# A change to a kernel

A Trainium2 kernel in raw Bass. Each change is traced through the code before it is run; then its result is given, and at the end why.

## The inputs

From the reference program:

~~~python
D_MODEL = 1024
BATCH = 1
SEQ = 256
DEPTH = 1
N_MEM = 256
EPS = 1e-6
GLA_HEADS = 4
GLA_DK = D_MODEL // 16
GLA_DV = D_MODEL // 8
GLA_RANK = 16
GLA_GATE_NORMALIZER = 16.0
GLA_CHUNK = 64
MOBA_HEADS = 4
MOBA_DH = D_MODEL // 16
MOBA_BLOCK = 256
MOBA_TOPK = 3
MOBA_QBLOCK = 128
MEM_HEADS = 4
MEM_DH = D_MODEL // 16
GLA_QK_W = GLA_HEADS * GLA_DK
GLA_V_W = GLA_HEADS * GLA_DV
MOBA_W = MOBA_HEADS * MOBA_DH
MEM_W = MEM_HEADS * MEM_DH
D_MIX = GLA_V_W + MOBA_W + MEM_W
IN_SPLITS = (GLA_QK_W, GLA_QK_W, GLA_V_W, GLA_V_W, GLA_RANK, MOBA_W, MOBA_W, MOBA_W, MEM_W)
D_IN = sum(IN_SPLITS)
N_GROUPS = 4
EXPERTS_PER_GROUP = 8
N_EXPERTS = N_GROUPS * EXPERTS_PER_GROUP
MOE_TOPK = 2
MOE_FF = D_MODEL // 2
MOE_BLOCK = 128
DEPTH_2 = 2
HEAD_DIM = 64
N_EVEN = (DEPTH_2 + 1) // 2
N_ODD = DEPTH_2 // 2
A_HEADS = D_MODEL // (4 * HEAD_DIM)
B_HEADS = D_MODEL // (2 * HEAD_DIM)
IDX_HEADS = 8
IDX_DIM = 64
TOPK_MAX = 256
C_HEADS = D_MODEL // HEAD_DIM
C_KV_HEADS = C_HEADS // 4
def setup_inputs(seed=0):
    out = dict(first_inputs(seed))
    for name, value in second_inputs(seed + 1).items():
        if name != "x":
            out[name + "_2"] = value
    return out
def setup_inputs(seed=0):
    import zlib
    import numpy as np
    out = dict(_drawn_inputs(seed))
    spreads = {}
    factors = {'mem_norm_g': 8.0,
     'gla_out_norm_g': 3.13,
     'moba_q_norm_g': 6.432,
     'moba_k_norm_g': 5.605,
     'mem_q_norm_g': 8.0,
     'mem_k_norm_g': 8.0,
     'b_router_group': 8.0,
     'b_router_expert': 3.456,
     'norm_mix_2': 3.986,
     'norm_ffn_2': 7.991,
     'qn_a_2': 8.0,
     'kn_a_2': 8.0,
     'lam_q1_2': 4.741,
     'lam_k1_2': 4.222,
     'lam_q2_2': 8.0,
     'lam_k2_2': 8.0,
     'subln_a_2': 35.774,
     'qn_b_2': 8.0,
     'kn_b_2': 8.0,
     'qn_c_2': 44.858,
     'kn_c_2': 50.283,
     'sinks_c_2': 64.0}
    for name, (base, spread) in spreads.items():
        noise = np.random.default_rng([zlib.crc32(name.encode()), seed]).standard_normal(out[name].shape)
        drawn = base * np.exp(spread * noise) if base else spread * noise
        out[name] = jnp.asarray(drawn.astype(out[name].dtype))
    for name, factor in factors.items():
        out[name] = (out[name] * factor).astype(out[name].dtype)
    return out
~~~

## The kernel

This version passes the check below. Parts that the changes do not touch are left out, as marked.

~~~python
import numpy as np
import concourse.bass as bass
from concourse import mybir
from contextlib import ExitStack
FP = mybir.dt.float32
FR = mybir.dt.float32r
I32 = mybir.dt.int32
U32 = mybir.dt.uint32
ALU = mybir.AluOpType
ACT = mybir.ActivationFunctionType
AXX = mybir.AxisListType.X
NEG = -1.0e30
EPS = 1e-6
NS = 32
NR = 5
NX = 32
MR = 2
class Chain:
    def __init__(self, e, own):
        self.e, self.own, self.n, self.last = e, own, {}, None
    def __call__(self, op, *args, up=None, **kw):
        if self.last:
            self.e.wait_ge(*self.last)
        sem = up or self.own
        op(*args, **kw).then_inc(sem, 1)
        self.n[sem.name] = self.n.get(sem.name, 0) + 1
        self.last = (sem, self.n[sem.name])
class Count:
    def __init__(self):
        self.n = {}
    def next(self, sem, by=1):
        self.n[sem.name] = self.n.get(sem.name, 0) + by
# ... lines 33 to 35 left out
class Side:
# ... lines 37 to 50 left out
    def until(self, ev, *names):
        while any(n not in ev for n in names):
            self.go(1)
class Feed:
    def __init__(self, begin, side, use=None):
        self.begin, self.side, self.use, self.fed, self.then = begin, side, use, [], {}
    def __call__(self, i):
        self.begin(i)
        self.side.go(2)
        self.fed.append(i)
        if len(self.fed) > 2:
            self.one()
    def one(self):
        i = self.fed.pop(0)
        if self.use:
            self.use(i)
        if i in self.then:
            self.then.pop(i)()
    def drain(self):
        while self.fed:
            self.one()
    def product(self, i0, n, then):
        self.then[i0 + n - 1] = then
        for i in range(i0, i0 + n):
            self(i)
def pipeline(n, *stages):
    for t in range(n + max(lag for lag, _ in stages)):
        for lag, stage in stages:
            if 0 <= t - lag < n:
# ... lines 80 to 122 stand in the diff
        for q in range(n):
            self.feed(k, q)
    def out_loads(self, j):
        self.moe["wo", j] = [self.load("w", ("wo", j, u)) for u in range(2)]
    def out_proj(self, j):
        self.first["wo", j] = len(self.chunks)
# ... lines 129 to 196 stand in the diff
    ctx = ExitStack()
    with ctx:
        part = [ctx]
        def sb(name, shape, dt=FP):
            return part[0].enter_context(nc.sbuf_tensor(name, shape, dt))
# ... lines 202 to 205 left out
        def scope():
            if part[0] is not ctx:
                part[0].close()
            part[0] = ctx.enter_context(ExitStack())
        def sem(name):
            return ctx.enter_context(nc.semaphore(name))
        ring, ringR = both("ring", [128, NR, 4096])
# ... lines 213 to 215 left out
        sc = sb("sc", [128, 1024])
        ident = sb("ident", [128, 128])
        ones = sb("ones", [128, 128])
# ... lines 219 to 227 left out
        wgk = sb("wgk", [17, 256])
        rows = sb("rows", [1, 512])
        flag = sb("flag", [1, 1], I32)
# ... lines 231 to 237 stand in the diff
        iotI = sb("iotI", [128, 32], I32)
        lrT = sb("lrT", [17, 256])
        s4 = sb("s4", [128, 8, 8])
# ... lines 241 to 249 left out
        wo = sb("wo", [128, 2, 32])
        scI = sc[:, 768:1024].bitcast(I32)
# ... lines 252 to 269 left out
        ps = [ctx.enter_context(nc.psum_tensor(f"ps{i}", [128, 512], FP)) for i in range(8)]
# ... lines 271 to 280 left out
        s_hi, s_lo, s_use, s_half = sem("s_hi"), sem("s_lo"), sem("s_use"), sem("s_half")
        s_xd = sem("s_x_added")
        s_ev = sem("s_evacuated")
        s_wlrh, s_wlr, s_gqe, s_lrp, s_lr = [sem("s_" + n) for n in ("wlr_hi", "wlr_lo", "gqk", "lr_product", "lr")]
        s_hsq, s_hred, s_hd, s_ht, s_hv = [sem("s_head_" + n) for n in ("squared", "summed", "normed", "turned", "copied")]
        s_z, s_gt, s_ge, s_gp, s_gn, s_gl = [sem("s_gate_" + n) for n in ("z", "abs", "exp", "plus", "log", "log_sigmoid")]
        s_cu, s_cum, s_ke, s_ex1, s_exq, s_ex2, s_gT = [sem("s_" + n) for n in (
            "cum_product", "cum", "kend_exp", "exp_cum", "q_decayed", "exp_minus_cum", "k_decayed")]
        s_kt, s_kend, s_ds, s_sst, s_r = [sem("s_" + n) for n in ("kend_turned", "kend", "dstate", "state", "silu_r")]
        s_at0, s_gs, s_ga, s_gvp, s_go = [sem("s_gla_" + n) for n in ("zero", "scores", "masked", "values", "out")]
# ... lines 291 to 297 stand in the diff
            "logits", "logits_copied", "logits_turned", "read", "eg", "eg_exp", "w2", "w2_exp", "M", "rank", "flag")]
        s_sel, s_gx, s_xg = [sem("s_gather_" + n) for n in ("sel", "product", "out")]
        s_mm, s_si, s_mul, s_ht_, s_hid, s_y = [sem("s_moe_" + n) for n in (
            "slot", "silu", "hid", "turned", "copied", "y")]
# ... lines 302 to 304 left out
        s_rowlam, s_lamx, s_lam2, s_lamp, s_lam = [sem("s_lam_" + n) for n in ("dots", "exp", "row", "product", "lam")]
# ... lines 306 to 309 left out
        plan = make_plan()
        nload = len(plan.loads)
        m0, m1_ = plan.experts[0], plan.experts[-1]
        order, slot, before = list(range(NR)), [], {}
        last_in = {}
        for k in range(nload):
# ... lines 316 to 319 left out
            z = order.pop(0)
            order.append(z)
            slot.append(z)
            before[k] = last_in.get(z)
            last_in[z] = k
        landed, used = [], [0] * (NR + MR)
        for k, what in enumerate(plan.loads):
            used[slot[k]] += 32 if what[0] == "gu" else 16
            landed.append((s_w[slot[k]], used[slot[k]]))
        freed = {}
# ... lines 330 to 336 stand in the diff
            return ring[:, slot[k], :] if slot[k] < NR else more[:, slot[k] - NR, :]
        first = plan.first
        nch = plan.end
        def chunk(i, a, XF):
            k, q = plan.chunks[i]
            cut = lambda z: z.rearrange("p (a b) -> p a b", a=a)
            return (cut(ring[:, slot[k], 1024 * q:1024 * q + 1024]), cut(ringR[:, slot[k], 1024 * q:1024 * q + 1024]),
# ... lines 344 to 346 left out
        def source(name):
            w_in, We, Wo = A["w_in"][0], A["w_in_even_2"][0], A["w_in_odd_2"][0]
            at = {"gqk": (w_in, 0, 512), "mqk": (w_in, 1552, 512), "mkv": (A["w_mem_kv"][0], 0, 512),
                  "mvq": (w_in, 2064, 512), "gv": (w_in, 512, 512), "gr": (w_in, 1024, 512), "ak": (We, 512, 512),
                  "aq": (We, 0, 512), "av": (We, 1024, 512), "kvi": (We, 2048, 512), "tli": (We, 2504, 256),
                  "bq": (We, 1536, 512), "kvo": (Wo, 1024, 512), "q0": (Wo, 0, 512), "q1": (Wo, 512, 512)}
            if name in at:
                w, c0, n = at[name]
# ... lines 355 to 362 left out
        def rows_of(n, ap=None):
            a = at_[0]
            at_[0] += n
            row = sc[a - first_[0]:a - first_[0] + n, 128 * len(blocks):128 * len(blocks) + 128]
# ... lines 367 to 385 left out
        cnd = rows_of(8, r128(A["c_2"][0]))[0]
        def vec64(name):
            c, row = rows_of(1)
# ... lines 389 to 418 left out
        gv, gr, mqk, mvq = [two(R1[:, 1024 * i:1024 * i + 1024], 2) for i in range(4)]
# ... lines 420 to 423 left out
        at = two(R2[:, 2560:3072], 4)
# ... lines 425 to 428 left out
        ak, aq, av, bq, kvi = [two(R1c[:, 1024 * i:1024 * i + 1024], 2) for i in (1, 0, 2, 3, 4)]
# ... lines 430 to 443 left out
        qo, kvo, kk = two(R1c[:, 0:2048], 2), two(R1c[:, 2048:3072], 2), two(R1c[:, 3072:4096], 2)
# ... lines 445 to 509 left out
        def sync(sp):
            def load(k):
                what = plan.loads[k]
                if before[k] is not None:
                    sp.wait_ge(*freed[before[k]])
                elif slot[k] >= NR:
                    sp.wait_ge(s_hn0, 3)
                dst = place(k)
                if what[0] == "gu":
                    _, l, u = what
                    w = dst.rearrange("p (m c n) -> p m c n", m=2, c=8)
                    for m, name in enumerate(("ffn_gate_2", "ffn_up_2")):
                        sp.dma_start(w[:, m], nat(A[name][l], 0, 8, 256 * u, 256 * u + 256)).then_inc(s_w[slot[k]], 16)
                    return
                if what[0] == "ada":
                    _, l, i = what
                    src = nat(A["ada_w_2"][l], 0, 8, 512 * i, 512 * i + 512)
                elif what[0] == "moe":
                    _, name, g, q = what
                    w = A[name][0, 4 * g:4 * g + 4]
                    if name == "w_down":
                        src, dst = w[:, 128 * q:128 * q + 128, :].rearrange("e p n -> p e n"), dst.rearrange("p (e n) -> p e n", e=4)
                    else:
                        src = w.rearrange("e (p c) n -> p e c n", c=8)[:, :, 2 * q:2 * q + 2, :]
                        dst = dst.rearrange("p (e c n) -> p e c n", e=4, c=2)
                    sp.dma_start(dst, src).then_inc(s_w[slot[k]], 16)
                    return
                else:
                    src = source(what[1])
                dst = dst[:, 0:src.shape[1] * src.shape[2]].rearrange("p (a b) -> p a b", a=src.shape[1])
                sp.dma_start(dst, src).then_inc(s_w[slot[k]], 16)
            for row, ap in rows_first:
                sp.dma_start(row, ap).then_inc(s_rows0, 16)
# ... lines 543 to 573 left out
        def gpsimd(pool):
            G = Chain(pool, s_pool)
            side = Side()
            steps = lambda n: iter(range(n))
            G(pool.memset, ident[:, :], 0.0)
            G(pool.affine_select, out=ident[:, :], in_=ident[:, :], compare_op=ALU.not_equal, fill=1.0, base=0,
              pattern=[[-1, 128]], channel_multiplier=1)
            G(pool.memset, ones[:, :], 1.0, up=s_ident)
            G(pool.affine_select, out=gmask[:, :], in_=ones[:, :], compare_op=ALU.is_ge, fill=0.0, base=0,
              pattern=[[1, 128]], channel_multiplier=-1)
            G(pool.memset, gmask[0:64, 64:128], 0.0)
            G(pool.affine_select, out=strict[:, :], in_=ones[:, :], compare_op=ALU.is_ge, fill=0.0, base=-1,
              pattern=[[1, 128]], channel_multiplier=-1)
            G(pool.iota, scI, pattern=[[1, 256]], base=-128, channel_multiplier=-1, up=s_masks)
            pool.wait_ge(s_negcopy, 1)
            G(pool.affine_select, out=negd[:, :], in_=negd[:, :], compare_op=ALU.is_ge, fill=NEG, base=128,
              pattern=[[-1, 256]], channel_multiplier=1)
# ... lines 591 to 622 stand in the diff
                yield
            def indexer(a):
# ... lines 625 to 627 left out
                G(pool.affine_select, out=sco[:, 0:w], in_=sco[:, 0:w], compare_op=ALU.is_ge, fill=-3.0e38, base=128 * a,
# ... lines 629 to 631 left out
            def then_bq():
                yield from steps(4)
                ev.add("bT")
# ... lines 635 to 641 stand in the diff
            feed.drain()
            side.until(ev, "qk")
            attend(2, 2)
            side.add(steps(5))
# ... lines 646 to 669 stand in the diff
            C = Count()
            side, ev = Side(), set()
            steps = lambda n: iter(range(n))
            act_op = act.activation
            two4 = lambda z: z.rearrange("p (j n) -> p j n", j=4)
# ... lines 675 to 694 stand in the diff
                if i >= 3:
                    act.wait_ge(s_use, i - 2)
                copy(wh, w, up=s_hi)
                ada(("f", i))
            def evacuate(dst, bs, i):
                act.wait_ge(s_use, i + 1)
                for a in range(2):
                    copy(dst[:, a, :], ps[bs[a]][:, 0:dst.shape[2]], up=s_ev)
# ... lines 703 to 706 left out
            def norm(dst, src, ss, ready, junk=None):
                S(act_op, st[:, 250:251], ones[:, 0:1], ACT.Sqrt)
# ... lines 709 to 731 left out
            def attend(n, beside):
                at_n = attns[n]
                def scores(u):
                    side.go(beside)
                    if n == 3 and u == 4:
                        side.until(ev, "sel1")
                    ada(("u", n, u))
                def weights(u):
                    U, unit = at_n.u0 + u, at_n.units[u]
                    z, w = s4[:, U % 8, :], unit.nk + (unit.sink is not None)
                    for m in range(2):
                        pm = at_n.pb[:, U % 4, 257 * m:257 * m + w]
                        act.wait_ge(s_mx, 2 * U + m + 1)
                        S(act_op, pm, pm, ACT.Exp, bias=z[:, m:m + 1], scale=-1.0, accum_out=z[:, 2 + m:3 + m], up=s_ex)
                def copies(u):
                    U, w = at_n.u0 + u, 128 * at_n.units[u].blocks
                    act.wait_ge(s_tr, U + 1)
                    if U >= 2:
                        act.wait_ge(s_pv, all_values[U - 2])
                    copy(at_n.pT[:, U % 2, 0:w], ps[4 + U % 2][:, 0:w], up=s_cp)
                def fins(u):
                    unit = at_n.units[u]
                    if unit.last and unit.lam is None:
                        act.wait_ge(s_pv, at_n.pv[u])
                        copy(hH[:, unit.dst, unit.out], ps[6][:, unit.out], up=s_oh)
                pipeline(len(at_n.units), (4, copies), (5, fins), (1, weights), (0, scores))
# ... lines 758 to 766 left out
            def modulated(l, which, tb, *ready):
                norm(hn, x, st[:, 24:26], ready)
                for c in range(8):
                    tmp = RRc[:, 256 * (c % 4):256 * (c % 4) + 256]
                    if c % 2:
# ... lines 772 to 774 left out
                        S(act_op, tmp, ps[4 + c % 4][:, 0:256], ACT.Identity, bias=modc[:, l, which, c:c + 1],
                          scale=st[:, 96 + c:97 + c])
# ... lines 777 to 934 left out
            def ffn(l, tb, adds):
                def fin(u):
                    act.wait_ge(s_use, first["gu", l] + 4 * u + 4)
                    if l or u:
                        act.wait_ge(s_hf, 11 * l + u)
                    for i in range(2):
                        S(act_op, sc[:, 256 * i:256 * i + 256], ps[2 * ((u + 1) % 3) + i][:, 0:256], ACT.Silu, up=s_fs)
                    yield
                    act.wait_ge(s_fm, 2 * (11 * l + u) + 2)
                    copy(hfH[:, 2 * u:2 * u + 2, :], sc[:, 0:512].rearrange("p (k n) -> p k n", k=2), up=s_fh)
                    yield
                    ev.update({("hid", l, 2 * u), ("hid", l, 2 * u + 1)})
                def next_fin(u):
                    side.end()
                    side.add(fin(u))
                def use(i):
                    if i >= first["dn", l]:
                        side.until(ev, ("hid", l, i - first["dn", l]))
                feed = Feed(lambda i: begin(i, XFc), side, use)
                for u in range(11):
                    feed.then[first["gu", l] + 4 * u + 3] = lambda u=u: next_fin(u)
                for i in range(first["gu", l], first["dn", l] + 22):
# ... lines 957 to 964 stand in the diff
            def work_kvo():
                yield from headnorm(heads(kvo[:, :, 0:256]), 4)
# ... lines 967 to 970 left out
            feed = Feed(lambda i: begin(i, XFc), side)
            feed.then[first["kvo"] + 3] = ends("kvo", kvo, [0, 1], work_kvo())
            for i in range(4):
                if i == 2:
                    ada(("n", 1, 0))
                    modulated(1, 0, 48, [(s_xd, 10)], [(s_xd, 12)])
                feed(first["kvo"] + i)
            feed.product(first["q0"], 4, ends("q0", qo[:, :, 0:512], [2, 3], work_q(0)))
            feed.product(first["q1"], 4, ends("q1", qo[:, :, 512:1024], [4, 5], work_q(1)))
            feed.drain()
            side.until(ev, "qk0")
            attend(4, 1)
            ada(("o", 2))
            out_proj(2, 56, XFc, t4.end)
            ffn(1, 56, 16)
        @block.vector
        def vector(dve):
            V = Chain(dve, s_dve)
            C = Count()
            side, ev = Side(), set()
# ... lines 991 to 1002 stand in the diff
                          adac[l][j][:, 4 * u:4 * u + 4], ALU.add, up=s_modc)
            def begin(i, XF):
# ... lines 1005 to 1007 left out
                ada(("f", i))
            def root(var, n, up=None):
# ... lines 1010 to 1014 left out
                V(stt, out=q, in0=y, scalar=-0.5, in1=y, op0=ALU.mult, op1=ALU.mult)
                V(tt, q, q, var, ALU.mult)
                V(stt, out=var, in0=q, scalar=1.5, in1=y, op0=ALU.add, op1=ALU.mult, up=up)
# ... lines 1018 to 1057 left out
            def attend(n, beside):
                at_n = attns[n]
                def scores(u):
                    side.go(beside)
                    if n == 3 and u == 4:
                        side.until(ev, "sel1")
                    ada(("u", n, u))
                def weights(u):
                    U, unit = at_n.u0 + u, at_n.units[u]
                    z, nk, k = s4[:, U % 8, :], unit.nk, U % 4
                    if U >= 4:
                        dve.wait_ge(s_tr, U - 3)
                    if unit.sink is not None:
                        V(dve.tensor_copy, two(at_n.pb[:, k, :], 2)[:, :, nk:nk + 1], unit.sink.unsqueeze(2))
                    dve.wait_ge(s_sc, 2 * U + 2)
                    for m in range(2):
                        V(dve.tensor_tensor_reduce, at_n.pb[:, k, 257 * m:257 * m + nk], ps[2 * (U % 2) + m][:, 0:nk], unit.bias,
                          -unit.slopes[m], 3.0e38 if unit.sink is None else unit.sink[:, m:m + 1], ALU.add, ALU.min,
                          z[:, m:m + 1], up=s_mx)
                def norms(u):
                    U, unit = at_n.u0 + u, at_n.units[u]
                    z, p = s4[:, U % 8, :], two(at_n.pb[:, U % 4, :], 2)[:, :, 0:unit.nk]
                    dve.wait_ge(s_ex, 2 * U + 2)
                    V(dve.reciprocal, z[:, 4:6], z[:, 2:4])
                    if unit.lam is None:
                        V(tt, p, p, z[:, 4:6].unsqueeze(2).to_broadcast([128, 2, unit.nk]), ALU.mult, up=s_nm)
                    else:
                        V(tt, z[:, 5:6], z[:, 5:6], unit.lam, ALU.mult)
                        V(ts, p[:, 1], p[:, 1], z[:, 5:6], None, ALU.mult)
                        V(stt, out=p[:, 0], in0=p[:, 0], scalar=z[:, 4:5], in1=p[:, 1], op0=ALU.mult, op1=ALU.subtract, up=s_nm)
                def fins(u):
                    unit = at_n.units[u]
                    if unit.lam is not None:
                        dve.wait_ge(s_pv, at_n.pv[u])
                        V(dve.tensor_copy, mix[:, unit.a, 128 * unit.dst:128 * unit.dst + 128], ps[6][:, 0:128], up=s_fin)
                    elif unit.last:
# ... lines 1094 to 1100 stand in the diff
                    for c in range(4):
                        dve.wait_ge(*C.next(s_tH))
                        V(stt, out=hL[:, c, :], in0=ps[4 + c][:, 0:256], scalar=gc, in1=hH[:, c, :].bitcast(FP), op0=ALU.mult,
                          op1=ALU.subtract, up=s_tL)
                for c in range(8):
                    begin(first["wo", j] + c, XF)
            def add_x(gate, n, end):
                for a in range(2):
# ... lines 1109 to 1112 left out
                    if gate is not None and C.n.get("s_ada_gate"):
                        dve.wait_ge(*C.now(s_gate))
                    for d in range(2):
                        xs = x[:, a, 512 * d:512 * d + 512]
                        if gate is None:
# ... lines 1118 to 1172 left out
            def work_v():
# ... lines 1174 to 1176 left out
                for hp in range(2):
                    yield
                    for n in range(3):
# ... lines 1180 to 1183 left out
                        else:
                            V(stt, out=sst[:, hp, n, :], in0=sst[:, hp, n - 1, :], scalar=dec[:, 4 * hp + n:4 * hp + n + 1],
                              in1=p, op0=ALU.mult, op1=ALU.add, up=s_sst)
            feed = Feed(lambda i: begin(i, XF), side)
# ... lines 1188 to 1195 left out
            for a, b, g in ((0, 2, g_mbq), (2, 6, g_qa), (6, 10, g_qb), (10, 18, g_qc)):
                V(ts, qcol[:, a:b], qcol[:, a:b], g, None, ALU.mult)
# ... lines 1198 to 1204 stand in the diff
            feed.product(first["gr"], 4, lambda: None)
            feed.drain()
# ... lines 1207 to 1209 left out
            headturn(mqT, 2, g_meq, [4], scale=0.125)
            headturn(mkT, 2, g_mek, [6])
            def gla_scores(u):
# ... lines 1213 to 1217 left out
                V(dve.copy_predicated, at[:, u % 4, :], gmask[:, :].bitcast(U32), ps[u % 4][:, 0:128], up=s_ga)
            pipeline(8, (0, gla_scores))
            def head_norm128():
                q = sc[:, 0:512].rearrange("p (h d) -> p h d", d=128)
# ... lines 1222 to 1296 left out
            V(ts, wo[:, :, :], r_, float(NS), None, ALU.is_ge)
            V(tt, wo[:, :, :], wo[:, :, :], wt[:, :, :], ALU.mult)
            V(dve.tensor_reduce, st[:, 88:89], ps[6][:, 64:96], AXX, ALU.max)
            V(dve.tensor_copy, flag[0:1, 0:1], st[0:1, 88:89], up=s_flag)
            def select(g):
                for a in range(2):
                    br = rk[:, a, 4 * g:4 * g + 4].unsqueeze(2).to_broadcast([128, 4, 32])
                    V(tt, sel[:, g % 2, a], br, bi[:, 0:4, :], ALU.is_equal, up=s_sel)
            def gathered(g):
                for h in range(2):
                    dve.wait_ge(s_gx, 2 * g + h + 1)
                    V(tt, xg[:, g % 2, 4 * h:4 * h + 4, :], ps[6 + h][:, :].rearrange("p (c n) -> p c n", c=4),
                      g_ffn[:, 4 * h:4 * h + 4].unsqueeze(2).to_broadcast([128, 4, 128]), ALU.mult, up=s_xg)
            def scattered(g):
                for a in range(2):
                    for d in range(2):
                        xs = x[:, a, 512 * d:512 * d + 512]
                        dve.wait_ge(s_sx, 4 * g + 2 * a + d + 1)
# ... lines 1315 to 1321 stand in the diff
                bw = wt[:, a, :].unsqueeze(2).to_broadcast([128, 32, 32])
                br = rk[:, a, :].unsqueeze(2).to_broadcast([128, 32, 32])
                V(tt, slots_w, br, bi, ALU.is_equal)
# ... lines 1325 to 1377 left out
            def work_tli():
                dve.wait_ge(s_ev, 20)
# ... lines 1380 to 1441 left out
            def ffn(l, tb, n):
                def fin(u):
                    yield
                    tmp = two(sc[:, 0:512], 2)
                    for i in range(2):
                        dve.wait_ge(s_fs, 2 * (11 * l + u) + i + 1)
                        V(tt, tmp[:, i], tmp[:, i], ps[2 * ((u + 1) % 3) + i][:, 256:512], ALU.mult, up=s_fm)
                    yield
                    dve.wait_ge(s_fh, 11 * l + u + 1)
                    V(tt, hfL[:, 2 * u:2 * u + 2, :], tmp, hfH[:, 2 * u:2 * u + 2, :].bitcast(FP), ALU.subtract, up=s_hf)
                    ev.update({("hid", l, 2 * u), ("hid", l, 2 * u + 1)})
                def next_fin(u):
                    side.end()
                    side.add(fin(u))
                def use(i):
                    if i >= first["dn", l]:
                        side.until(ev, ("hid", l, i - first["dn", l]))
                feed = Feed(lambda i: begin(i, XFc), side, use)
                for u in range(11):
                    feed.then[first["gu", l] + 4 * u + 3] = lambda u=u: next_fin(u)
                for i in range(first["gu", l], first["dn", l] + 22):
                    if i == first["gu", l] + 2:
# ... lines 1464 to 1471 stand in the diff
            def work_kvo():
                yield from headnorm(heads(kvo[:, :, 0:256]), 4, st[:, 128:144], 1.0)
                for a in range(2):
                    for i in range(2):
                        o = kk[:, a, :].rearrange("p (h i d) -> p h i d", h=4, i=2)[:, :, i, :]
                        V(dve.tensor_copy, o, kvo[:, a, 0:256].rearrange("p (h d) -> p h d", d=64),
# ... lines 1478 to 1484 left out
            feed = Feed(lambda i: begin(i, XFc), side)
            feed.then[first["kvo"] + 3] = ends(work_kvo())
            for i in range(4):
                if i == 2:
                    add_x(gates[:, 0, 1, :], 3, first["kvo"])
# ... lines 1490 to 1496 left out
            attend(4, 1)
            ada(("o", 2))
            out_proj(2, None, hL_at, XFc)
            ffn(1, 56, 4)
            add_x(gates[:, 1, 1, :], 5, first["dn", 1] + 22)
        @block.tensor
        def tensor(pe):
# ... lines 1504 to 1506 left out
            free = {}
            def take(*banks):
                for b in banks:
                    if b in free:
                        pe.wait_ge(*free.pop(b))
            def mm(out, lhsT, rhs, start, stop):
                return pe.matmul(out, lhsT, rhs, start=start, stop=stop, skip_group_check=True)
            def tr(out, in_):
# ... lines 1515 to 1531 stand in the diff
                    else:
                        for n in range(4):
                            t = mm(ps[7][:, n:n + 1], acc[:, 128 * n:128 * n + 128], ones[:, 0:1], True, True)
                        t.then_inc(s_ac, 1)
                        free[7] = C.next(s_modc)
            def turn_rows(b):
                a, n = blocks[b]
                take(7)
                tr(ps[7][:, 0:n], sc[0:n, 128 * b:128 * b + 128]).then_inc(s_ct, 1)
                free[7] = (s_cols, b + 1)
            def turn(src, bs, lay=None):
                for c in range(8):
                    b = bs[c % len(bs)]
                    take(b)
# ... lines 1546 to 1548 left out
                    free[b] = C.next((s_rt1 if c % 2 else s_rt0) if lay else s_tL)
# ... lines 1550 to 1618 left out
            def attend(n, beside, ready):
                at_n = attns[n]
                def scores(u):
# ... lines 1622 to 1627 left out
                    for m in range(2):
                        b = 2 * (U % 2) + m
                        take(b)
                        mm(ps[b][:, 0:unit.nk], unit.q[m], unit.k[m], True, True).then_inc(s_sc, 1)
# ... lines 1632 to 1709 left out
            def work_v():
# ... lines 1711 to 1717 left out
                for hp in range(2):
                    yield
                    for n in range(3):
# ... lines 1721 to 1723 left out
                        pe.wait_ge(s_ev, 8)
# ... lines 1725 to 1805 left out
            mm(ps[6][:, 64:96], ones[:, :], M[:, 1, :], False, True).then_inc(s_rank, 1)
# ... lines 1807 to 1816 left out
            def up(g, m):
# ... lines 1818 to 1820 left out
                for q in range(4):
                    n = 12 * g + 4 * m + q
                    w = place(plan.experts[n]).rearrange("p (e c n) -> p e c n", e=4, c=2)
                    pe.wait_ge(*landed[plan.experts[n]])
# ... lines 1825 to 1839 left out
            def down(g):
# ... lines 1841 to 1850 left out
                for j in range(4):
                    n = 12 * g + 8 + j
                    w = place(plan.experts[n]).rearrange("p (e n) -> p e n", e=4)
                    pe.wait_ge(*landed[plan.experts[n]])
# ... lines 1855 to 1913 left out
            take(7)
            pe.wait_ge(s_lam2, 1)
            mm(ps[7][:, 0:1], ones[0:1, :], rows[0:1, 452:453], True, True)
            mm(ps[7][:, 1:17], ones[0:1, :], rows[0:1, 40:56], True, True).then_inc(s_lamp, 1)
            free[7] = (s_lam, 1)
            def work_ak():
                yield from steps(4)
            def work_aq():
                pe.wait_ge(s_hd, 4)
                headturn(ak, 4, [6, 7])
                yield from steps(5)
            def work_av():
                pe.wait_ge(s_hd, 5)
                headturn(aq, 4, [6, 7])
                ev.add("qk")
                yield
            def work_tli():
                yield
                headturn(kvi[:, :, 128:512], 3, [7])
                yield
                pe.wait_ge(s_ik, 1)
                headturn(tli[:, :, 56:184], 1, [7])
                headturn(ikd, 1, [7])
                yield
            def indexer(a):
                w = 128 * (a + 1)
                for hp in range(4):
                    take(7)
                    pe.wait_ge(s_hv, 12)
                    for i in range(2):
                        if i:
                            pe.wait_ge(s_ix, 8 * a + 2 * hp + 1)
                        mm(ps[7][:, w * i:w * i + w], iqT[64 * i:64 * i + 64, hp, 128 * a:128 * a + 128],
                           ikT[64 * i:64 * i + 64, 0, 0:w], True, True).then_inc(s_ix, 1)
                    free[7] = C.next(s_rl)
# ... lines 1949 to 1978 left out
            def ffn(l, tb, n):
# ... lines 1980 to 1985 left out
                def used(i):
# ... lines 1987 to 1999 left out
                    if q == 0:
                        take(*bs)
# ... lines 2002 to 2004 left out
                    for a in range(2):
                        for c in range(4):
                            for p, (x_, z) in enumerate(((hH, wh), (hL_ff, wh), (hH, wl))):
                                t = mm(ps[bs[a]][:, 256 * m:256 * m + 256], z[:, c, 128 * a:128 * a + 128],
                                       x_[:, 4 * ch + c, :], ch == 0 and c == 0 and p == 0, ch == 1 and c == 3 and p == 2)
                    t.then_inc(s_use, 1)
                    if q == 3:
                        for b in bs:
                            free[b] = C.next(s_fm)
                feed = Feed(begin, side, used)
                for u in range(11):
                    feed.then[first["gu", l] + 4 * u + 3] = lambda u=u: next_fin(u)
                for i in range(first["gu", l], first["dn", l] + 22):
# ... lines 2018 to 2025 stand in the diff
            def work_kvo():
                yield from steps(4)
# ... lines 2028 to 2034 left out
            feed = Feed(begin, side, use)
            for q in range(4):
                how[first["kvo"] + q] = ([0, 1], 512, q, q == 3, hH, hL_at, XFc, 40)
            feed.then[first["kvo"] + 3] = ends(work_kvo())
            for i in range(4):
                if i == 2:
                    ada(("n", 1, 0))
                    turn_hn(6)
                feed(first["kvo"] + i)
# ... lines 2044 to 2074 left out
~~~

## The check

Each version is built for the chip and then run in the instruction-level simulator with its race detector on. The run must end, and the outputs must be finite and agree with the reference within bounds. A version can fail by a data race, a semaphore race, a deadlock, NaN or inf, wrong values, a read of memory that it has not written, or a refusal by the build. The simulator fills memory that was never written with NaN and refuses most reads of bytes that still belong to an earlier tile. The race detector takes semaphore waits and drains, with what follows from them, as order. Queue order serves between TensorE's matmuls and transposes, except in the row-tile case below; on another engine it does not order a compute instruction's write after an earlier compute instruction's read, whatever the distance. It also counts as data races, when nothing orders them, two engines on one PSUM bank and 32-partition quadrant, reads included; two matmuls from different row tiles of one tiling mode into one bank and quadrant; and two Pool instructions in which different Q7 cores both read or both write the same 16 partitions, the cores being counted from each operand's start partition. A wait on an engine's compute instruction covers its earlier compute instructions. Most reads of SBUF or PSUM bytes last written under another tensor's name are refused, padding included.

## Change 1, to the kernel above

~~~diff
--- before.py
+++ after.py
@@ -80,43 +80,24 @@
                 stage(t - lag)
 class Plan:
     def __init__(self):
-        self.loads, self.ada_order, self.rows, self.closes = [], [], {}, {}
+        self.loads, self.ada_order, self.rows = [], [], {}
         self.chunks, self.first = [], {}
-        self.wdone = []
-        self.todo = [(l, i) for l in range(2) for i in range(12)]
-        self.at, self.unit, self.pending = 8, -1, []
-        self.rate = 0
+        self.pending = None
         self.moe, self.experts = {}, []
     def load(self, kind, *what):
         self.loads.append((kind, *what))
         return len(self.loads) - 1
     def feed(self, load, q):
-        i = len(self.chunks)
         self.chunks.append((load, q))
-        for _ in range(self.rate):
-            self.step(("f", i))
-    def step(self, point):
-        if self.at == 8:
-            if not self.todo:
-                return
-            l, i = self.todo.pop(0)
-            self.unit += 1
-            self.ada_order.append((l, i, self.load("ada", l, i)))
-            self.at = 0
-        self.rows.setdefault(point, []).append((self.unit, self.at))
-        if self.at == 7:
-            self.pending.append(self.unit)
-        self.at += 1
-        if self.at == 3:
-            self.close(point)
     def close(self, point):
-        if self.pending:
-            v = self.pending.pop(0)
-            self.rows.setdefault(point, []).append((v, "close"))
-    def until(self, left, point):
-        while len(self.todo) > left or self.at < 8:
-            self.step(point)
+        if self.pending is not None:
+            self.rows.setdefault(point, []).append((self.pending, "close"))
+            self.pending = None
+    def ada(self, point):
         self.close(point)
+        v = self.pending = len(self.ada_order)
+        self.ada_order.append((v // 12, v % 12, self.load("ada", v // 12, v % 12)))
+        self.rows.setdefault(point, []).append((v, "run"))
     def product(self, name, n, part=None):
         k = self.load("w", name)
         self.first[name] = len(self.chunks)
@@ -129,68 +110,64 @@
         for k in self.moe["wo", j]:
             for q in range(4):
                 self.feed(k, q)
-    def units(self, blk, n, rows, wo_at=None, j=None):
+    def units(self, blk, n, runs, wo_at=None, j=None):
         for u in range(n):
-            for _ in range(rows):
-                self.step(("u", blk, u))
+            if u in runs:
+                self.ada(("u", blk, u))
             if u == wo_at:
                 self.out_loads(j)
-    def ffn(self, l, left):
+    def ffn(self, l, first_runs, runs):
         self.first["gu", l] = len(self.chunks)
         for u in range(11):
             k = self.load("gu", l, u)
             for q in range(4):
-                self.rate = 1 if u or q > 1 else 0
                 if u == 0 and q == 2:
-                    self.until(left, ("n", l, 2))
+                    for _ in range(first_runs):
+                        self.ada(("n", l, 2))
+                    self.close(("n", l, 2))
                 self.feed(k, q)
         self.first["dn", l] = len(self.chunks)
         for u in range(6):
-            if u == 5:
-                self.rate = 0
-                self.until(12 - 12 * l, ("d", l))
             k = self.load("w", ("dn", l, u))
             for q in range(min(4, 22 - 4 * u)):
+                if 4 * u + q in runs:
+                    self.ada(("f", len(self.chunks)))
                 self.feed(k, q)
-        self.rate = 0
 def make_plan():
     p = Plan()
     for name in ("gqk", "mqk", "mkv"):
         p.product(name, 4)
-    p.rate = 1
     for name in ("mvq", "gv", "gr"):
         p.product(name, 4)
-    p.rate = 0
-    p.units(1, 8, 2, 2, 0)
-    p.until(20, ("o", 0))
+    p.units(1, 8, (0, 2, 4, 6), 2, 0)
+    p.close(("o", 0))
     p.out_proj(0)
     for g in range(NX // 4):
         for name in ("w_gate", "w_up", "w_down"):
             for q in range(4):
                 p.experts.append(p.load("moe", name, g, q))
-    p.rate = 1
     for name in ("ak", "aq", "av", "kvi"):
         p.product(name, 4)
     p.product("tli", 2)
     p.product("bq", 4)
-    p.rate = 0
-    p.units(2, 8, 1)
-    p.units(3, 8, 2, 0, 1)
+    p.units(2, 8, (0, 2, 4, 6))
+    p.units(3, 8, (0, 2, 4, 6), 2, 1)
     p.out_proj(1)
-    p.ffn(0, 14)
+    p.ffn(0, 2, (4, 10))
     k = p.load("w", "kvo")
     p.first["kvo"] = len(p.chunks)
     p.feed(k, 0)
     p.feed(k, 1)
-    p.until(8, ("n", 1, 0))
+    p.ada(("n", 1, 0))
+    p.ada(("n", 1, 0))
     p.feed(k, 2)
     p.feed(k, 3)
     p.product("q0", 4)
     p.product("q1", 4)
-    p.units(4, 16, 2, 6, 2)
-    p.until(6, ("o", 2))
+    p.units(4, 16, (2, 4, 6, 8, 10, 12), 8, 2)
+    p.close(("o", 2))
     p.out_proj(2)
-    p.ffn(1, 2)
+    p.ffn(1, 0, ())
     p.end = len(p.chunks)
     return p
 def build(nc, A, out_ap, dbg):
@@ -231,7 +208,8 @@
         modc = sb("modc", [128, 2, 4, 8])
         gates = sb("gates", [128, 2, 2, 1024])
         cs = sb("cs", [128, 8])
-        accs = [sc[:, 512:1024], sb("acc", [128, 512])[:, :]]
+        acc = sb("acc", [128, 512])
+        csr = sb("csr", [128, 8, 32])
         qcol = sb("qcol", [128, 18])
         zero = sb("zero", [128, 1])
         iot = sb("iot", [128, 32])
@@ -291,7 +269,7 @@
         s_gla = sem("s_gla")
         s_sc, s_mx, s_ex, s_nm, s_tr, s_cp, s_pv, s_oh, s_fin = [sem("s_attn_" + n) for n in (
             "scores", "max", "exp", "normed", "turned", "copied", "values", "out_hi", "out")]
-        s_csx, s_cs, s_arow, s_aadd, s_ac, s_gate, s_modc = [sem("s_ada_" + n) for n in ("cs_exp", "cs", "row", "add", "closed", "gate", "col")]
+        s_csx, s_cs, s_ar, s_acp, s_ac, s_gate, s_modc = [sem("s_ada_" + n) for n in ("cs_exp", "cs", "run", "copied", "closed", "gate", "col")]
         s_gc = sem("s_gc")
         s_rt0, s_rt1 = sem("s_router_turned_dve"), sem("s_router_turned_act")
         s_lgp, s_lgT, s_lgt, s_lg, s_eg, s_egx, s_w2, s_w2x, s_M, s_rank, s_flag = [sem("s_router_" + n) for n in (
@@ -330,7 +308,7 @@
         for i, (k, q) in enumerate(plan.chunks):
             freed[k] = (s_use, i + 1)
         for v, (_, _, k) in enumerate(plan.ada_order):
-            freed[k] = (s_aadd, 7 * v + 7)
+            freed[k] = (s_ar, v + 1)
         for m, k in enumerate(plan.experts):
             freed[k] = (s_mm, m + 1)
         def place(k):
@@ -591,32 +569,17 @@
             G(pool.affine_select, out=negw[:, :], in_=negd[:, :], compare_op=ALU.is_ge, fill=NEG, base=-1,
               pattern=[[1, 256]], channel_multiplier=-1)
             G(pool.iota, iotI[:, :], pattern=[[1, 32]], base=0, channel_multiplier=0, up=s_iota)
-            def ada(point):
-                for v, c in plan.rows.get(point, ()):
-                    if c == "close" or c == 0:
-                        continue
-                    k = plan.ada_order[v][2]
-                    pool.wait_ge(s_arow, 8 * v + c + 1)
-                    G(pool.tensor_tensor, accs[v % 2], accs[v % 2], ring[:, slot[k], 512 * c:512 * c + 512], ALU.add,
-                      up=s_aadd)
             def attend(n, beside):
                 for u in range(len(attns[n].units)):
                     side.go(beside)
                     if n == 3 and u == 4:
                         side.until(ev, "sel1")
-                    ada(("u", n, u))
             G(pool.memset, zero[:, :], 0.0)
             for c, values in enumerate(slope_cols):
                 for r, value in zip(rows2, values):
                     G(pool.memset, qcol[r, c:c + 1], float(value), up=s_slopes)
-            for i in range(first["gr"] + 4):
-                ada(("f", i))
             pool.wait_ge(s_gT, 1)
             G(pool.memset, at, 0.0, up=s_at0)
-            attend(1, 1)
-            ada(("o", 0))
-            for i in range(first["wo", 0], first["ak"]):
-                ada(("f", i))
             ev = set()
             def then_av():
                 ev.add("qk")
@@ -635,7 +598,7 @@
                 yield
                 yield from indexer(0)
                 yield from indexer(1)
-            feed = Feed(lambda i: ada(("f", i)), side)
+            feed = Feed(lambda i: None, side)
             for name, n, work in (("ak", 4, steps(4)), ("aq", 4, steps(5)), ("av", 4, then_av()), ("kvi", 4, steps(3)),
                                   ("tli", 2, steps(3)), ("bq", 4, then_bq())):
                 feed.product(first[name], n, lambda work=work: side.add(work))
@@ -646,24 +609,6 @@
             side.until(ev, "sel0", "bT")
             attend(3, 2)
             side.end()
-            for i in range(first["wo", 1], first["gu", 0]):
-                ada(("f", i))
-            for l in range(2):
-                for i in range(first["gu", l], first["dn", l] + 22):
-                    if i == first["gu", l] + 2:
-                        ada(("n", l, 2))
-                    if i == first["dn", l] + 20:
-                        ada(("d", l))
-                    ada(("f", i))
-                if l == 0:
-                    for i in range(first["kvo"], first["q1"] + 4):
-                        ada(("f", i))
-                        if i == first["kvo"] + 1:
-                            ada(("n", 1, 0))
-                    attend(4, 1)
-                    ada(("o", 2))
-                    for i in range(first["wo", 2], first["wo", 2] + 8):
-                        ada(("f", i))
         @block.scalar
         def scalar(act):
             S = Chain(act, s_act)
@@ -675,20 +620,14 @@
             def copy(out, in_, scale=1.0, up=None):
                 S(act_op, out, in_, ACT.Copy, scale=scale, up=up)
             def ada(point):
-                for v, c in plan.rows.get(point, ()):
+                for v, what in plan.rows.get(point, ()):
                     l, i, k = plan.ada_order[v]
-                    if c == "close":
-                        if i // 2 in (2, 5):
-                            act.wait_ge(s_ac, v + 1)
-                            copy(gates[:, l, i // 6, 512 * (i % 2):512 * (i % 2) + 512], ps[7][:, :], up=s_gate)
-                        continue
-                    w = ring[:, slot[k], 512 * c:512 * c + 512]
-                    if c == 0:
-                        act.wait_ge(*landed[k])
-                        act.wait_ge(s_cs, 1)
-                        if v >= 2:
-                            act.wait_ge(s_ac, v - 1)
-                    copy(w if c else accs[v % 2], w, scale=cs[:, c:c + 1], up=s_arow)
+                    if what == "run":
+                        act.wait_ge(s_ar, v + 1)
+                        copy(acc[:, :], ps[7][:, :], up=s_acp)
+                    elif i // 2 in (2, 5):
+                        act.wait_ge(s_ac, v + 1)
+                        copy(gates[:, l, i // 6, 512 * (i % 2):512 * (i % 2) + 512], ps[7][:, :], up=s_gate)
             def begin(i, XF):
                 w, wl, wh = chunk(i, 1, XF)
                 act.wait_ge(*landed[plan.chunks[i][0]])
@@ -957,8 +896,6 @@
                     if i == first["gu", l] + 2:
                         ada(("n", l, 2))
                         modulated(l, 2, tb, [(s_xd, adds - 2)], [(s_xd, adds)])
-                    if i == first["dn", l] + 20:
-                        ada(("d", l))
                     feed(i)
                 feed.drain()
             ffn(0, 40, 8)
@@ -991,12 +928,12 @@
             steps = lambda n: iter(range(n))
             tt, ts, stt = dve.tensor_tensor, dve.tensor_scalar, dve.scalar_tensor_tensor
             def ada(point):
-                for v, c in plan.rows.get(point, ()):
+                for v, what in plan.rows.get(point, ()):
                     l, i, k = plan.ada_order[v]
                     j, u = i // 2, i % 2
-                    if c == "close" and j in (2, 5):
+                    if what == "close" and j in (2, 5):
                         C.next(s_gate)
-                    elif c == "close":
+                    elif what == "close":
                         dve.wait_ge(s_ac, v + 1)
                         dve.wait_ge(*all_small)
                         V(tt, modc[:, l, {0: 0, 1: 1, 3: 2, 4: 3}[j], 4 * u:4 * u + 4], ps[7][:, 0:4],
@@ -1094,7 +1031,7 @@
                         dve.wait_ge(s_oh, at_n.oh[u])
                         V(tt, at_n.hL[:, unit.dst, unit.out], ps[6][:, unit.out], hH[:, unit.dst, unit.out].bitcast(FP), ALU.subtract,
                           up=s_fin)
-                pipeline(len(at_n.units), (5, fins), (1, weights), (2, norms), (0, scores))
+                pipeline(len(at_n.units), (1, weights), (2, norms), (5, fins), (0, scores))
             def out_proj(j, gain, hL, XF):
                 if gain:
                     V(ts, gc, gain[0], gain[1], None, ALU.mult, up=s_gc)
@@ -1198,7 +1135,8 @@
             dve.wait_ge(s_csx, 1)
             V(ts, cs[:, :], cs[:, :], 1.0, None, ALU.add)
             V(dve.reciprocal, cs[:, :], cs[:, :])
-            V(tt, cs[:, :], cs[:, :], cnd, ALU.mult, up=s_cs)
+            V(stt, out=cs[:, :], in0=cs[:, :], scalar=1.0 / 32.0, in1=cnd, op0=ALU.mult, op1=ALU.mult)
+            V(dve.tensor_copy, csr[:, :, :], cs[:, :].unsqueeze(2).to_broadcast([128, 8, 32]), up=s_cs)
             feed.product(first["mkv"], 4, ends(headnorm(heads(mkv[:, :, 0:256]), 4, st[:, 128:144], 1.0)))
             feed.product(first["mvq"], 4, ends(work_vq()))
             feed.product(first["gv"], 4, ends(work_v()))
@@ -1315,7 +1253,6 @@
                         V(tt, xs, xs, ps[5 if d else 2][:, :], ALU.add, up=s_xs)
             select(0)
             gathered(0)
-            dve.wait_ge(s_ac, 3)
             for a in range(2):
                 if a:
                     dve.wait_ge(s_tg, 2)
@@ -1464,8 +1401,6 @@
                         add_x(gates[:, l, 0, :], n, first["gu", l])
                         ada(("n", l, 2))
                         modulated(l, 2, g_ffn2[l], hL_ff, tb)
-                    if i == first["dn", l] + 20:
-                        ada(("d", l))
                     feed(i)
                 feed.drain()
             ffn(0, 40, 2)
@@ -1515,17 +1450,24 @@
                 n = in_.shape[0]
                 return pe.transpose(out, in_, ident[0:n, 0:n])
             def ada(point):
-                for v, c in plan.rows.get(point, ()):
-                    if c != "close":
+                for v, what in plan.rows.get(point, ()):
+                    l, i, k = plan.ada_order[v]
+                    take(7)
+                    if what == "run":
+                        w = ring[:, slot[k], :].rearrange("p (c n) -> p c n", c=8)
+                        pe.wait_ge(*landed[k])
+                        if v == 0:
+                            pe.wait_ge(s_cs, 1)
+                        for c in range(8):
+                            t = mm(ps[7][32 * (c % 4):32 * (c % 4) + 32, :], csr[:, c, :], w[:, c, :], c < 4, c >= 4)
+                        t.then_inc(s_ar, 1)
+                        free[7] = (s_acp, v + 1)
                         continue
-                    l, i, k = plan.ada_order[v]
-                    acc = accs[v % 2]
-                    take(7)
-                    pe.wait_ge(s_aadd, 7 * v + 7)
+                    pe.wait_ge(s_acp, v + 1)
                     if i // 2 in (2, 5):
                         if v == 4:
                             pe.wait_ge(*all_small)
-                        mm(ps[7][:, :], ones[:, :], acc, True, False)
+                        mm(ps[7][:, :], ones[:, :], acc[:, :], True, False)
                         mm(ps[7][:, :], ones[0:1, :], gates[0:1, l, i // 6, 512 * (i % 2):512 * (i % 2) + 512], False,
                            True).then_inc(s_ac, 1)
                         free[7] = C.next(s_gate)
@@ -1929,6 +1871,7 @@
                 yield
             def work_tli():
                 yield
+                pe.wait_ge(s_ev, 18)
                 headturn(kvi[:, :, 128:512], 3, [7])
                 yield
                 pe.wait_ge(s_ik, 1)
@@ -2018,8 +1961,6 @@
                     if i == first["gu", l] + 2:
                         ada(("n", l, 2))
                         turn_hn(n)
-                    if i == first["dn", l] + 20:
-                        ada(("d", l))
                     feed(i)
                 feed.drain()
             ffn(0, 32, 5)
~~~

### Trace

1. Hunks in order.
- Plan: each ada unit becomes one "run" and one "close" at named points.
- units, ffn, make_plan: new points; wo loads move; ("d", l) goes.
- SBUF: `accs` becomes one `acc`; new `csr` [128, 8, 32].
- Semaphores: s_arow, s_aadd become s_ar, s_acp; `freed[k] = (s_ar, v + 1)`.
- Pool: all ada work and the attend(1), attend(4) calls go.
- ACT ada: run copies ps[7] to `acc`; close copies ps[7] to `gates`.
- ("d", l) calls removed on ACT, DVE, PE.
- DVE ada: renames. DVE attend: stage order weights, norms, fins, scores.
- DVE: `cs` scaled by 1/32, broadcast into `csr`, up s_cs.
- DVE: `dve.wait_ge(s_ac, 3)` removed.
- PE ada: eight matmuls into ps[7] by quadrant; close reads `acc`.
- PE work_tli: new `pe.wait_ge(s_ev, 18)`.

2. Unit numbering. v // 12 = l, v % 12 = i, j = i // 2.
- Block 1, u = 0, 2, 4, 6: v0..3; ("o", 0) closes v3.
- Block 2: v4..7. Block 3: v8..11.
- ("n", 0, 2): close 11, run 12, close 12, run 13, close 13.
- dn chunks 4 and 10: run 14; close 14, run 15.
- ("n", 1, 0): close 15, run 16, close 16, run 17.
- Block 4, u = 2..12: v18..23; ("o", 2) closes 23.
Total 4 + 4 + 4 + 2 + 2 + 2 + 6 = 24 = 2 × 12.

3. Is each value closed before use?
- Layer 0 mix shift and scale, v0..3, close by ("o", 0), ahead of "ak".
- Layer 0 mix gate, v4 and v5, closes in block 2; add_x uses it in ffn(0).
- Layer 0 ffn shift and scale, v6..9, close in block 3; gate v11 closes at ("n", 0, 2), before add_x at kvo i == 2.
- Layer 1 mix, v12..15: v15 closes in `ada(("n", 1, 0))`, the line before `modulated(1, 0, ...)`.
- v16 closes at ("n", 1, 0), v17 at ("u", 4, 2); v18..23 by ("o", 2).
All precede their readers. The `("o", 1)` point has no rows, and v11 stays pending in `acc` until its close; no run lies between.

4. Arithmetic. Matmul c writes partitions 32(c % 4)..+32 with lhsT `csr[:, c, :]` [128, 32] and rhs [128, 512]; 512 fp32 fills one bank. c = 0..3 start, c = 4..7 accumulate. The Trainium skill, PSUM — Partial Sum Buffer, states that a first matmul clears bits only on the quadrants it writes and that groups in different quadrants are independent, so quadrant q holds chunk q plus chunk q + 4. Each quadrant has 32 equal rows; the close sums 128 partitions with `ones`: 32 × (1/32) × the sum over eight chunks. That equals the old total. Does another reader use the scaled `cs`? The old ACT `scale=cs[...]` is removed, and no other printed line reads it.

5. Legality. The Trainium skill, TensorE: Matmul & The Clock Gate, lists output starts 0, 32, 64 and 96 as column tiles, and both operands start at partition 0 with K = 128, so all eight share one row tile. Both operands are FP. `ring` is written by DMA under that name. `csr` adds 1 KiB per partition; the SBUF total cannot be formed since the allocations at 219–227 and 241–269 are left out.

6. Semaphores, first trips. v0: `take(7)`, `landed[k]`, s_cs ≥ 1, s_ar → 1, `free[7] = (s_acp, 1)`. ACT waits s_ar ≥ 1, writes all of `acc`, s_acp → 1. Close 0: PE waits s_acp ≥ 1, reads `acc`, s_ac → 1, `free[7]` = s_modc 1. DVE reads ps[7][:, 0:4] after s_ac ≥ 1. Run 1 takes bank 7 at s_modc ≥ 1.
Can ACT overwrite `acc` for v1 while close 0 reads it? ACT waits s_ar ≥ 2, from a matmul after close 0, and a wait on an engine's compute instruction covers its earlier compute instructions. v23: s_ar, s_acp, s_ac each end at 24. The ring slot is reloaded after `(s_ar, v + 1)`, which follows the last read.

7. Does another user of bank 7 collide between run and close? The result leaves to `acc` at once, and headturn, indexer, turn_rows and the lam product go through `take(7)`. ACT, DVE and PE all call `side.go(beside)` and then `ada(("u", n, u))`, so the order of bank 7 users agrees. Direct users without take: `gathered` reads ps[6 + h], after ("o", 0); its PE writers are left out. Close 3 leaves `free[7]` = s_modc 4, and DVE's own Chain orders its read before `select(0)` raising s_sel.

8. Removed `dve.wait_ge(s_ac, 3)`. It guarded `slots_w` against the PE read of `accs[0]` in `sc[:, 512:1024]`. That alias is gone, and DVE has waited s_ac ≥ 4 at ("o", 0) anyway.

9. Removed Pool waits. Of the waits on other engines, only s_arow waits go. The `at` memset still waits s_gT and raises s_at0; the indexer lines with their waits (625–631) are left out. Through s_aadd, PE formerly learned ACT's progress; the new s_acp wait keeps a PE-on-ACT edge at each close. In the ak..bq stretch no ada runs any more, and the added `s_ev ≥ 18` covers the kvi evacuation: two increments per product, kvi at 18 and tli at 20, matching `dve.wait_ge(s_ev, 20)`. work_ak and work_aq wait on s_hd.

10. Cycles in attend. At tick t PE's stage order (1632–1709) is left out. ACT: copies(t−4), fins(t−5), weights(t−1), then scores(t) with the wait on s_ar. DVE: weights(t−1), norms(t−2), fins(t−5), then the close wait on s_ac. weights(t−1) needs s_tr ≥ U − 3, the turn of unit t−5, and s_sc of unit t−1, issued before PE's ada in tick t−1. After a gate close, the run in that ada needs ACT's copy in tick t−1, which follows ACT weights(t−2), needing DVE weights(t−2) from tick t−1, ahead of DVE's ada. Close at tick t needs s_acp from tick t−2. Run at tick t after a close needs s_modc from DVE's tick t, after fins(t−5), which needs s_pv of unit t−5; that closes if PE issues the values of t−5 before scores(t), the same need the old close placed on the following `take(7)`. No printed cycle.

11. Does the fins move leave a bank 6 conflict? DVE reads ps[6] after s_oh or s_pv and raises s_fin as before; only its place in the DVE Chain shifts by two stages. The PE wait on s_fin is left out.

12. Ring order. Loads enter in plan order: ada v0, v1 (u = 2), wo, wo, v2, v3, with NR = 5. v2 reuses the slot five loads back: gr, v0, v1, wo0, wo1 precede it, so it follows gr. v3 follows v0. Block 3: v8, v9, wo, wo, v10, v11: v10 follows v7, v11 follows v8. Block 4: v21 at u = 8, wo, wo, v22, v23: v22 follows v18, v23 follows v19. No ada load waits on a wo slot. At ("n", 0, 2): gu0 is half used, then v12 and v13 follow wo slots only: order wo0, wo1, v10, v11, gu0, v12, v13, so v12 follows wo0 and v13 wo1, both used before gu0. At kvo: v16, v17 follow dn loads already consumed once the feed drains.

13. Weighing. No fault follows from the printed lines. The riskiest new access is ACT's write of the single `acc` against PE's close read, closed by `act.wait_ge(s_ar, v + 1)`. Remaining doubt: SBUF space for `csr`, the output at partition 96, and edges lost in the ak..bq stretch. The forecast is a pass.

Verdict before the run: it passes the check (chance of passing: 62 in 100).

### Result

The version passed the check. It also gave the right result on a Trainium2 chip.

## Why change 1 passed

A near version failed with a data race:

~~~text
RaceCondition: Single-core race (core 0)
READ(R_c) without proper synchronization with prior op WRITE(R_c) which is Activation instruction #240, but this READ is only synchronized with Activation instructions through #239.
Prior Instruction I-2018 : ACT Activation wait:S[s_hi]>=50 out=[dt.float32@R_c_set+4096:[[13312, 128], [1, 512]]] in=[dt.float32@ps0_set:[[512, 128], [1, 512]], 0, 1, 0] func=ActivationFunctionType.Copy  update:S[s_evacuated]++1
[cut]
~~~

From that version to this one:

~~~diff
--- before.py
+++ after.py
@@ -1872,4 +1872,5 @@
             def work_tli():
                 yield
+                pe.wait_ge(s_ev, 18)
                 headturn(kvi[:, :, 128:512], 3, [7])
                 yield
~~~

The change moves the ada sums onto TensorE. Those accesses close on printed lines: ACT overwrites the single `acc` only after `act.wait_ge(s_ar, v + 1)`, PE reads it after `pe.wait_ge(s_acp, v + 1)`, and bank 7 passes through `take(7)`.

The weak place was a side effect. The new plan schedules no ada work between "ak" and "bq". In the kernel above, the close of v5 there had ACT copy `ps[7]` into `gates` after its copies into `kvi`, and PE's next `take(7)` waited on that copy's `s_gate`; that chain likely ordered ACT's copies into `kvi` before PE read them (not run).

The rule comes from the check: only semaphore waits and drains, with what follows from them, order two engines. The near version lacked `pe.wait_ge(s_ev, 18)`. Its message names a read of `R_c` synchronized only through Activation instruction #239, against the write at #240: I-2018, a Copy of 512 fp32 from `ps0_set` to `R_c_set+4096`, raising `s_evacuated`. Offset 4096 = 1024 × 4 is where `kvi` starts if `R1c` begins the tensor. The reader is cut from the message; it is likely PE's `headturn(kvi[:, :, 128:512], 3, [7])`.

`evacuate` raises `s_ev` twice per product. With `dve.wait_ge(s_ev, 20)` in `work_tli`, the two `kvi` copies are likely increments 17 and 18, so the wait covers both.

The trace in hindsight. Step 9 decided it: it saw that no ada runs between ak and bq and tied `s_ev ≥ 18` to the kvi evacuation, inferring 18 from `dve.wait_ge(s_ev, 20)`. Step 6 closed the `acc` reuse. Step 9's last sentence is false: on PE, `work_ak` only yields, and `work_aq` and `work_av` wait on `s_hd`. Step 3 is false for v6, which closes in block 2 at u = 6; v7 to v9 close in block 3, and all still precede their readers.

Step 12 is false in "v22 follows v18, v23 follows v19". The loads run v18, v19, v20, v21, wo0, wo1, v22, v23; five back from v22 is v19, from v23 is v20. Neither waits on a wo slot. The step's "No ada load waits on a wo slot" holds for blocks 1, 2, 3 and 4 but not for v12 and v13, since by its own next lines v12 and v13 follow wo0 and wo1. "v16, v17 follow dn loads" is false for v16: the loads run v15, dn3, dn4, dn5, kvo, v16, v17, so v16 follows v15 and v17 follows dn3. Each of these slots is used earlier in the plan, so the finding that the ring does not block stands.

Steps 5, 7, 9, 10 and 11 rested on left-out lines. The pass settles the space for `csr`, the order in attend and the edges between ak and bq; the chip run settles the output at partition 96 for these inputs.

To carry over. When a change takes interleaved side work out of a stretch of a raw Bass kernel, list the cross-engine orders that its waits gave transitively, and check that each TensorE read of an ACT-written buffer in that stretch still follows a wait on the writer's semaphore at the right count, its own or one that reaches TensorE through another engine's waits.
